# Staged operand preparation for the first projection pair, early tiles for the first two scan fetches, and a later dt task

A Trainium2 kernel in Tile, reviewed for correctness before it was run.

## The reference

~~~python
import jax, jax.numpy as jnp
from jax import lax
import numpy as np
D_MODEL = 1024
BATCH = 1
SEQ = 1024
DEPTH = 1
GM_WIDTH = D_MODEL
GM_GROUPS = 8
GM_GROUP_DIM = GM_WIDTH // GM_GROUPS
GM_CHUNK = 128
SSM_D_INNER = 2 * D_MODEL
SSM_HEAD_DIM = 64
SSM_HEADS = SSM_D_INNER // SSM_HEAD_DIM
SSM_GROUPS = 8
SSM_HEADS_PER_GROUP = SSM_HEADS // SSM_GROUPS
SSM_STATE = 128
SSM_CONV = 4
SSM_CHUNK = 128
SSM_CONV_DIM = SSM_D_INNER + 2 * SSM_GROUPS * SSM_STATE
N_BRANCH = 2
SPLITS = (
    GM_WIDTH,
    2 * GM_WIDTH,
    3 * GM_WIDTH,
    3 * GM_WIDTH + SSM_D_INNER,
    3 * GM_WIDTH + SSM_D_INNER + SSM_CONV_DIM,
    3 * GM_WIDTH + SSM_D_INNER + SSM_CONV_DIM + SSM_HEADS,
    3 * GM_WIDTH + SSM_D_INNER + SSM_CONV_DIM + SSM_HEADS + D_MODEL,
)
N_IN = 3 * GM_WIDTH + SSM_D_INNER + SSM_CONV_DIM + SSM_HEADS + N_BRANCH * D_MODEL
EPS = 1e-6
kernel_name = "hybrid_gmlp_ssd_gated_merge"
def rms_norm(x, w):
    xf = x.astype(jnp.float32)
    y = xf * lax.rsqrt(jnp.mean(xf * xf, axis=-1, keepdims=True) + EPS)
    return (y * w.astype(jnp.float32)).astype(x.dtype)
def layer_norm(x, w, b):
    xf = x.astype(jnp.float32)
    mu = jnp.mean(xf, axis=-1, keepdims=True)
    var = jnp.mean(jnp.square(xf - mu), axis=-1, keepdims=True)
    y = (xf - mu) * lax.rsqrt(var + EPS)
    return (y * w.astype(jnp.float32) + b.astype(jnp.float32)).astype(x.dtype)
def spatial_gating(u, v, ln_w, ln_b, w_s, b_s):
    b, s, _ = v.shape
    v = layer_norm(v, ln_w, ln_b)
    v = v.reshape(b, s // GM_CHUNK, GM_CHUNK, GM_GROUPS, GM_GROUP_DIM)
    mask = jnp.tril(jnp.ones((GM_CHUNK, GM_CHUNK), dtype=bool))
    w = jnp.where(mask[None], w_s, jnp.zeros_like(w_s))
    mixed = jnp.einsum('gts,bnsgd->bntgd', w, v) + b_s.T[None, None, :, :, None]
    return u * mixed.reshape(b, s, GM_WIDTH)
def causal_depthwise_conv(x, w, bias):
    k, ch = w.shape
    out = lax.conv_general_dilated(
        x, w[:, None, :], window_strides=(1,), padding=[(k - 1, 0)],
        dimension_numbers=('NWC', 'WIO', 'NWC'), feature_group_count=ch)
    return out + bias
def segsum_exp(a):
    t = a.shape[-1]
    cs = jnp.cumsum(a, axis=-1)
    diff = cs[..., :, None] - cs[..., None, :]
    mask = jnp.tril(jnp.ones((t, t), dtype=bool))
    return jnp.exp(jnp.where(mask, diff, -jnp.inf))
def ssd_scan(x, dt, a, bmat, cmat):
    b, s, h, p = x.shape
    q = SSM_CHUNK
    nc = s // q
    g, r, n = SSM_GROUPS, SSM_HEADS_PER_GROUP, SSM_STATE
    xd = (x * dt[..., None]).reshape(b, nc, q, g, r, p)
    adt = jnp.moveaxis((dt * a).astype(jnp.float32).reshape(b, nc, q, g, r), 2, -1)
    a_cs = jnp.cumsum(adt, axis=-1)
    bc = bmat.reshape(b, nc, q, g, n)
    cc = cmat.reshape(b, nc, q, g, n)
    decay = segsum_exp(adt)
    cb = jnp.einsum('bclgn,bcsgn->bcgls', cc, bc)
    y_diag = jnp.einsum('bcgls,bcgrls,bcsgrp->bclgrp', cb, decay, xd)
    decay_to_end = jnp.exp(a_cs[..., -1:] - a_cs)
    chunk_states = jnp.einsum('bcsgn,bcgrs,bcsgrp->bcgrpn', bc, decay_to_end, xd).astype(jnp.float32)
    chunk_decay = jnp.exp(a_cs[..., -1])
    def step(state, inp):
        cs, cd = inp
        return state * cd[..., None, None] + cs, state
    init = jnp.zeros((b, g, r, p, n), jnp.float32)
    _, prev_states = lax.scan(step, init, (jnp.moveaxis(chunk_states, 1, 0), jnp.moveaxis(chunk_decay, 1, 0)))
    prev_states = jnp.moveaxis(prev_states, 0, 1)
    y_off = jnp.einsum('bclgn,bcgrpn,bcgrl->bclgrp', cc, prev_states, jnp.exp(a_cs))
    return (y_diag + y_off).reshape(b, s, h, p).astype(x.dtype)
def hybrid_layer(x, c, ada_w, ada_b, norm_w, w_in, gm_ln_w, gm_ln_b, gm_ws, gm_bs,
                 conv_w, conv_b, dt_bias, a_log, d_skip, ssm_norm_w, w_proj_a, w_proj_b, w_out):
    b, s, _ = x.shape
    mod = jax.nn.silu(c) @ ada_w + ada_b
    shift, scale, gate = jnp.split(mod, 3, axis=-1)
    h = rms_norm(x, norm_w) * (1 + scale[:, None, :]) + shift[:, None, :]
    proj = h @ w_in
    gm_u, gm_v, gm_z, ssm_z, xbc, dt_raw, g_a, g_b = jnp.split(proj, SPLITS, axis=-1)
    y_a = spatial_gating(jax.nn.gelu(gm_u), jax.nn.gelu(gm_v), gm_ln_w, gm_ln_b, gm_ws, gm_bs) * jax.nn.silu(gm_z)
    xbc = jax.nn.silu(causal_depthwise_conv(xbc, conv_w, conv_b))
    xs, bm, cm = jnp.split(xbc, (SSM_D_INNER, SSM_D_INNER + SSM_GROUPS * SSM_STATE), axis=-1)
    dt = jax.nn.softplus((dt_raw + dt_bias).astype(jnp.float32))
    a = -jnp.exp(a_log.astype(jnp.float32))
    xh = xs.reshape(b, s, SSM_HEADS, SSM_HEAD_DIM)
    y_b = ssd_scan(xh, dt, a, bm.reshape(b, s, SSM_GROUPS, SSM_STATE), cm.reshape(b, s, SSM_GROUPS, SSM_STATE))
    y_b = y_b + xh * d_skip[:, None]
    yz = (y_b.reshape(b, s, SSM_D_INNER) * jax.nn.silu(ssm_z)).reshape(b, s, SSM_GROUPS, SSM_D_INNER // SSM_GROUPS)
    y_b = rms_norm(yz, ssm_norm_w.reshape(SSM_GROUPS, -1)).reshape(b, s, SSM_D_INNER)
    merged = jax.nn.sigmoid(g_a) * (y_a @ w_proj_a) + jax.nn.sigmoid(g_b) * (y_b @ w_proj_b)
    return x + gate[:, None, :] * (merged @ w_out)
def setup_inputs(seed: int = 0) -> dict:
    key = jax.random.key(seed)
    ks = jax.random.split(key, 24)
    nrm = jax.random.normal
    L, D = DEPTH, D_MODEL
    dt0 = jnp.exp(jax.random.uniform(ks[10], (L, SSM_HEADS), minval=np.log(1e-3), maxval=np.log(1e-1)))
    return {
        "x": nrm(ks[0], (BATCH, SEQ, D), jnp.float32),
        "c": nrm(ks[1], (BATCH, D), jnp.float32),
        "ada_w": nrm(ks[2], (L, D, 3 * D), jnp.float32) * D ** -0.5,
        "ada_b": 0.01 * nrm(ks[3], (L, 3 * D), jnp.float32),
        "norm_w": 1.0 + 0.1 * nrm(ks[4], (L, D), jnp.float32),
        "w_in": nrm(ks[5], (L, D, N_IN), jnp.float32) * D ** -0.5,
        "gm_ln_w": 1.0 + 0.1 * nrm(ks[6], (L, GM_WIDTH), jnp.float32),
        "gm_ln_b": 0.01 * nrm(ks[7], (L, GM_WIDTH), jnp.float32),
        "gm_ws": nrm(ks[8], (L, GM_GROUPS, GM_CHUNK, GM_CHUNK), jnp.float32) * GM_CHUNK ** -0.5,
        "gm_bs": 1.0 + 0.1 * nrm(ks[9], (L, GM_GROUPS, GM_CHUNK), jnp.float32),
        "conv_w": nrm(ks[11], (L, SSM_CONV, SSM_CONV_DIM), jnp.float32) * SSM_CONV ** -0.5,
        "conv_b": 0.01 * nrm(ks[12], (L, SSM_CONV_DIM), jnp.float32),
        "dt_bias": dt0 + jnp.log(-jnp.expm1(-dt0)),
        "a_log": jnp.log(jax.random.uniform(ks[13], (L, SSM_HEADS), minval=1.0, maxval=16.0)),
        "d_skip": 1.0 + 0.1 * nrm(ks[14], (L, SSM_HEADS), jnp.float32),
        "ssm_norm_w": 1.0 + 0.1 * nrm(ks[15], (L, SSM_D_INNER), jnp.float32),
        "w_proj_a": nrm(ks[16], (L, GM_WIDTH, D), jnp.float32) * GM_WIDTH ** -0.5,
        "w_proj_b": nrm(ks[17], (L, SSM_D_INNER, D), jnp.float32) * SSM_D_INNER ** -0.5,
        "w_out": nrm(ks[18], (L, D, D), jnp.float32) * D ** -0.5,
        "final_norm_w": 1.0 + 0.1 * nrm(ks[19], (D,), jnp.float32),
    }
def reference(x, c, ada_w, ada_b, norm_w, w_in, gm_ln_w, gm_ln_b, gm_ws, gm_bs, conv_w, conv_b,
              dt_bias, a_log, d_skip, ssm_norm_w, w_proj_a, w_proj_b, w_out, final_norm_w):
    for i in range(DEPTH):
        x = hybrid_layer(x, c, ada_w[i], ada_b[i], norm_w[i], w_in[i], gm_ln_w[i], gm_ln_b[i],
                         gm_ws[i], gm_bs[i], conv_w[i], conv_b[i], dt_bias[i], a_log[i], d_skip[i],
                         ssm_norm_w[i], w_proj_a[i], w_proj_b[i], w_out[i])
    return rms_norm(x, final_norm_w)
_drawn_inputs = setup_inputs
def setup_inputs(seed=0):
    import zlib
    import numpy as np
    out = dict(_drawn_inputs(seed))
    spreads = {}
    factors = {'ada_b': 5.493,
     'gm_ln_w': 3.422,
     'gm_ln_b': 39.527,
     'conv_b': 24.003,
     'd_skip': 20.294,
     'gm_bs': 2.72}
    for name, (base, spread) in spreads.items():
        noise = np.random.default_rng([zlib.crc32(name.encode()), seed]).standard_normal(out[name].shape)
        drawn = base * np.exp(spread * noise) if base else spread * noise
        out[name] = __import__('jax').numpy.asarray(drawn.astype(out[name].dtype))
    for name, factor in factors.items():
        out[name] = (out[name] * factor).astype(out[name].dtype)
    return out
~~~

## The kernel before

This version passed the check below.

Parts that the change does not touch are left out, as marked.

~~~python
from contextlib import ExitStack
import concourse.bass as bass
import concourse.tile as tile
from concourse import mybir
from concourse._compat import with_exitstack
from concourse.masks import make_identity
F32 = mybir.dt.float32
F32R = mybir.dt.float32r
I32 = mybir.dt.int32
AF = mybir.ActivationFunctionType
ALU = mybir.AluOpType
PSUM = bass.MemoryType.PSUM
DRAM = bass.MemoryType.DRAM
P = 128
D = 1024
S = 1024
KT = D // P
NCH = S // P
NG = 8
HPG = 4
NH = 32
HD = 64
EPS = 1e-6
COL_U, COL_V, COL_ZG = 0, 1024, 2048
COL_Z = 3072
COL_XBC = 5120
COL_DT = 9216
COL_GA, COL_GB = 9248, 10272
# ... lines 29 to 35 left out
):
    nc = tc.nc
    V, A, G, PE = nc.vector, nc.scalar, nc.gpsimd, nc.tensor
# ... lines 39 to 42 left out
    dram = ctx.enter_context(tc.tile_pool(name="dram", bufs=1, space=DRAM))
    def dt_(shape, name):
        return dram.tile(shape, F32, name=name, tag=name)
# ... lines 46 to 54 left out
    wb_d = [dram.tile([P, 5, 2, 512], F32, name=f"wb_d{k}", tag=f"wb_d{k}") for k in range(KT)]
    s_d = [dt_([P, 4, 6, 256], f"s_d{g}") for g in range(NG)]
    const = ctx.enter_context(tc.tile_pool(name="const", bufs=1))
    def cst(shape, name, dt=F32):
        return const.tile(shape, dt, name=name, tag=name)
# ... lines 60 to 104 left out
    hpool = tc.tile_pool(name="hpool", bufs=1, reuse_waits="tile")
    hp = hpool.__enter__()
    BN = ("b11", "b21", "t2", "t1", "t3", "b22", "t4")
    bop = {}
    for nm in BN:
        bop[nm] = [[hp.tile([P, 512], F32R, name=f"{nm}{v}{k}", tag=f"{nm}{v}{k}") for k in range(4)] for v in "hl"]
    KS = (0, 4, 1, 5, 2, 6, 3, 7)
    W0 = 288
    NB0 = 3
    ps0 = tc.tile_pool(name="ps0", bufs=1, space=PSUM)
    psum0 = ps0.__enter__()
    def ax(name, tag="pm"):
        return psum0.tile([P, 512], F32, name=name, tag=tag, bufs=1)
    hfs = {}
    def last_split(nm):
        hi, lo, t = bop[nm][0][3], bop[nm][1][3], hfs[{"t1": (3, 0), "t2": (7, 1), "t3": (3, 1), "t4": (7, 0)}[nm]]
        pin(A.copy(hi, t))
        pin(V.tensor_sub(lo, t, f32(hi)))
    w4pool = tc.tile_pool(name="w4pool", bufs=1, side="right", reuse_waits="tile")
    w4p = w4pool.__enter__()
    w4 = [w4p, 6]
    def wide(name, dt=F32):
        return w4[0].tile([P, S], dt, name=name, tag="w4", bufs=w4[1])
    with tc.tile_pool(name="p0", bufs=1, reuse_waits="tile") as p0:
        pxs = {(0, 0): ax("px0_0", "px")}
        pp = ax("pp")
        accw = [psum0.tile([P, 1024], F32, name=f"acc{i}", tag=f"acc{i}") for i in range(NB0)]
        accs = [[t[:, 0:512], t[:, 512:1024]] for t in accw]
        xt = [p0.tile([P, D], F32, name=f"x{t}", tag=f"x{t}") for t in range(NCH)]
        aw, wk = {}, {}
        pms, mds, hhs = {}, {}, {}
        def aw_tile(n):
            return p0.tile([P, KT, 2, P], F32, name=f"aw{n}", tag="aw", bufs=2)
# ... lines 138 to 144 left out
        pk = p0.tile([P, P], F32, name="pk", tag="pk")
        V.memset(pk, 0.0)
        scz = p0.tile([P, KT, 32], F32, name="scz", tag="scz")
        V.memset(scz, 0.0)
        pkb = p0.tile([P, 2, P], F32, name="pkb", tag="pkb")
# ... lines 150 to 161 left out
        def load_w0(n):
            k = KS[n]
            raw = p0.tile([P, W0], F32, name=f"w0r{n}", tag="w0r", bufs=2)
            hi = p0.tile([P, W0], F32R, name=f"w0h{n}", tag="w0h", bufs=2)
            lo = p0.tile([P, W0], F32R, name=f"w0l{n}", tag="w0l", bufs=2)
# ... lines 167 to 180 left out
        load_w0(1)
        at = 0
        for src, n in [(conv_b, 32), (ssm_norm_w, 16), (gm_ln_w, 8), (gm_ln_b, 8)]:
            load(pkb[at : at + n, 0], src[0].rearrange("(r q) -> r q", q=P))
            at += n
        load(pkb[:, 1], conv_w[0].rearrange("k (i q) -> (k i) q", q=P))
        def warm(n):
# ... lines 188 to 197 left out
        def matvec(n):
# ... lines 199 to 203 left out
            row = p0.tile([P, 256], F32, name=f"row{n}", tag="row", bufs=2)
            pin(V.tensor_copy(row, pm[:, 0:256]) if n == 0 else A.copy(row, pm[:, 0:256]))
            mds[n] = row
        def modulation(n):
# ... lines 208 to 210 left out
            md = p0.tile([P, 2], F32, name=f"md{n}", tag="md", bufs=3)
# ... lines 212 to 256 left out
        def t_parts(k):
            t_split("t3", k, hfs[k, 1])
            t_split("t4", k, hfs[k + 4, 0])
        def last_sums(step):
            b11, b12, b21, b22 = hfs[3, 0], hfs[3, 1], hfs.get((7, 0)), hfs.get((7, 1))
            if step == 0:
                V.tensor_sub(b11, b12, b11)
            elif step == 1:
                pin(V.tensor_sub(b12, b22, b12))
                pin(V.tensor_sub(b22, b22, b11))
                last_split("t1")
            else:
                pin(V.tensor_sub(b21, b21, b22))
# ... lines 270 to 280 left out
        sq0 = p0.tile([P, NCH], F32, name="sq0", tag="sq0")
        rs = p0.tile([P, NCH], F32, name="rs", tag="rs")
        junk = p0.tile([P, D], F32, name="junk", tag="junk")
# ... lines 284 to 346 left out
        for n in range(KT):
            todo = prepare(n + 1) if n + 1 < KT else {}
            for at, _ in enumerate(first_products(n), 1):
                if at == 1 and n + 2 < KT:
                    load_aw(n + 2)
                    load_w0(n + 2)
                if at == 1 and n == 1:
                    load(dtb, dt_bias.to_broadcast([P, NH]))
                    load(abc, a_log.to_broadcast([P, NH]))
                    load(dsk, d_skip.to_broadcast([P, NH]))
                if at in todo:
                    todo[at]()
                for f, kk in sums.get((n, at), ()):
                    f(kk)
                if at == 2 and 0 < n < KT - 1:
                    split_w0(n + 1)
                if n == 4 and at == 8:
                    small_parameters()
    wpool = tc.tile_pool(name="wpool", bufs=1, reuse_waits="tile")
    wp = wpool.__enter__()
    wspool = tc.tile_pool(name="wspool", bufs=1, reuse_waits="tile")
    wsp = wspool.__enter__()
    gmpool = tc.tile_pool(name="gmpool", bufs=1, side="right", reuse_waits="tile")
    gm = gmpool.__enter__()
    gxpool = tc.tile_pool(name="gxpool", bufs=1, side="right", reuse_waits="tile")
    gx = gxpool.__enter__()
    def first_gate(i):
        sg = wide(f"sg{i}")
        for h in range(2):
            pin(A.activation(sg[:, h * 512 : (h + 1) * 512], accs[i][h], AF.Tanh, scale=0.5))
        store(th_d[(i - 1) * P : i * P, :], sg)
    def first_dt():
        dtt = wide("dtt")[0:NH, :]
        for h in range(2):
            pin(V.tensor_copy(dtt[:, h * 512 : (h + 1) * 512], accs[0][h][0:NH, :]))
        store(dt_d, dtt)
    def bank(name):
        return psum.tile([P, 512], F32, name=name, tag="bk", bufs=8)
    tasks = []
    slot = [0]
    def later(delay, f, *a):
        tasks.append((slot[0] + delay, f, a))
    def run_tasks():
# ... lines 390 to 393 left out
            t[1](*t[2])
    def wt(name, tag, bufs, dt=F32R):
        return (wsp if tag == "ws" else wp).tile([P, 512], dt, name=name, tag=tag, bufs=bufs)
    def split(name, t, keep):
        hi, lo = wt(f"{name}h", "wh", 8), wt(f"{name}l", "wl", 8)
        keep(A.copy(hi, t))
        keep(V.tensor_sub(lo, t, f32(hi)))
        return hi, lo
    def pair_weights(name, c1, c2, pinned=False):
        a = {}
        for nm, col, k0 in (("11", c1, 0), ("21", c2, 0), ("22", c2, 4), ("12", c1, 4)):
            a[nm] = t = wt(f"a{nm}{name}", "ws", 8, F32)
            load(t.rearrange("p (k c) -> p k c", k=4),
                 w_in[k0 * P : (k0 + 4) * P, col : col + P].rearrange("(k p) c -> p k c", p=P))
        s1, s2, s4 = (wt(f"s{i}{name}", "ws", 8, F32) for i in (1, 2, 4))
        s3 = a["21"]
        parts = {"p1": a["11"], "p6": s2, "p7": s3, "p5": s1, "p4": a["22"], "p2": a["12"], "p3": s4}
        ops = {}
        def parts_of(*nms):
            for nm in nms:
                ops[nm] = split(f"{nm}{name}", parts[nm], pin if pinned else lambda i: i)
        if pinned:
            V.tensor_add(s1, s3, a["22"])
            V.tensor_sub(s2, s1, a["11"])
            parts_of("p1", "p2")
            last_split("t2")
            parts_of("p6")
            first_gate(2)
            parts_of("p5")
            last_split("t3")
            pin(V.tensor_sub(s3, a["11"], s3))
            parts_of("p7")
            first_gate(1)
            pin(V.tensor_sub(s4, a["12"], s2))
            parts_of("p3")
            last_split("t4")
            parts_of("p4")
            first_dt()
        else:
            G.tensor_add(s1, s3, a["22"])
            G.tensor_sub(s2, s1, a["11"])
            G.tensor_sub(s3, a["11"], s3)
            G.tensor_sub(s4, a["12"], s2)
            parts_of("p1", "p2", "p6", "p5", "p7", "p3", "p4")
        return ops
    def product(ps, l, bn, first=True):
        (lh, ll), (rh, rl) = l, bop[bn]
        for n, (lw, r) in enumerate(((lh, rh), (lh, rl), (ll, rh))):
            for k in range(4):
                pin(PE.matmul(ps, lw[:, k * P : (k + 1) * P], r[k], start=first and n + k == 0,
                              stop=n == 2 and k == 3, skip_group_check=not first))
        run_tasks()
    def pair(name, ops, done2, done1, after=None):
        keep = pin if after else lambda i: i
        after = after or (lambda n: None)
        def out(f, *a):
            with tc.high_priority():
                keep(f(*a))
        px = bank(f"x{name}")
        product(px, ops["p1"], "b11")
        c1 = first_c1 if name == "v0" else wide(f"c1{name}")
        out(A.copy, c1[:, 0:512], px)
        after(0)
        pz = bank(f"z{name}")
        product(pz, ops["p2"], "b21")
        out(V.tensor_add, c1[:, 0:512], c1[:, 0:512], pz)
        after(1)
        product(px, ops["p6"], "t2", False)
        out(A.copy, c1[:, 512:1024], px)
        after(2)
        py = bank(f"y{name}")
        product(py, ops["p5"], "t1")
        c2 = wide(f"c2{name}")
        out(A.copy, c2[:, 512:1024], py)
        after(3)
        product(px, ops["p7"], "t3", False)
        out(V.tensor_add, c2[:, 512:1024], c2[:, 512:1024], px)
        after(4)
        product(py, ops["p3"], "b22", False)
        out(V.tensor_add, c1[:, 512:1024], c1[:, 512:1024], py)
        done1(c1)
        product(px, ops["p4"], "t4", False)
        out(A.copy, c2[:, 0:512], px)
        done2(c2)
    bsb = gm.tile([P, D], F32, name="bsb", tag="bsb")
    first_c1 = gx.tile([P, S], F32, name="c1v0", tag="wst")
    wst = None
    bst = gx.tile([P, NCH, NG, 6], F32, name="bst", tag="bst")
    mv = gx.tile([P, NCH, 2], F32, name="mv", tag="mv")
    vr = gx.tile([P, 3, NCH], F32, name="vr", tag="vr")
    def dt_part1():
        dtt = wide("dtt2")[0:NH, :]
        load(dtt, dt_d)
        sm1 = wide("sm1").rearrange("p (a n) -> p a n", a=4)
        sm2 = wide("sm2").rearrange("p (a n) -> p a n", a=4)
        later(2, dt_part1a, dtt, sm1, sm2)
    def dt_part1a(dtt, sm1, sm2):
        v3 = lambda t: t.rearrange("p (a b) -> p a b", a=NCH)
# ... lines 492 to 500 left out
        A.activation(e, e, AF.Exp, scale=-1.0)
        later(2, dt_part1b, e, q, pl, dtr, dth, adt)
    def dt_part1b(e, q, pl, dtr, dth, adt):
        V.tensor_scalar_add(q, e, 2.0)
# ... lines 505 to 507 left out
        V.tensor_scalar_mul(pl, q, 1.0 / 19)
        later(2, dt_part1c, e, q, pl, dtr, dth, adt, (17, 15, 13, 11))
    def dt_part1c(e, q, pl, dtr, dth, adt, ms):
        for m in ms:
            V.scalar_tensor_tensor(pl, pl, 1.0 / m, q, op0=ALU.add, op1=ALU.mult)
        if ms[-1] == 11:
            later(2, dt_part1c, e, q, pl, dtr, dth, adt, (9, 7, 5, 3))
        else:
            later(2, dt_part1d, e, pl, dtr, dth, adt)
    def dt_part1d(e, pl, dtr, dth, adt):
        v3 = lambda t: t.rearrange("p (a b) -> p a b", a=NCH)
# ... lines 519 to 525 left out
        V.tensor_scalar_mul(dthq, dth, 2.0)
        later(4, dt_part2, dth, adt)
    def dt_part2(dth, adt):
        n = NCH * NH
# ... lines 530 to 536 left out
        V.tensor_mul(dde, dde, dthq)
        later(3, dt_part3)
    def dt_part3():
        act = wide("act")[0:NH, :]
# ... lines 541 to 546 left out
        for g in range(NG):
            store(acs_d[g].rearrange("s h t -> h s t"),
                  act[HPG * g : HPG * (g + 1), :].rearrange("h (s t) -> h s t", s=4))
    def mix_weights():
        load(bsb, gm_bs.rearrange("g t -> (g t)").unsqueeze(0).to_broadcast([P, D]))
        wsn = wide("wsn").rearrange("p (g s) -> p g s", g=NG)
        load(wsn, gm_ws.rearrange("g t s -> t g s"))
        G.affine_select(out=wsn, in_=wsn, compare_op=ALU.is_ge, fill=0.0, base=0,
                        pattern=[[0, NG], [-1, P]], channel_multiplier=1)
        later(4, mix_weights2, wsn)
    def mix_weights2(wsn):
        nonlocal wst
        wst = gx.tile([P, NG, P], F32, name="wst", tag="wst")
        for q in range(2):
# ... lines 561 to 563 left out
            V.tensor_copy(wst[:, q * 4 : q * 4 + 4, :], pw.rearrange("p (a b) -> p a b", a=4))
        later(3, mix_weights3)
    def mix_weights3():
        for q in range(2):
# ... lines 568 to 575 left out
    def gate_part(ks):
# ... lines 577 to 585 left out
        if ks[-1] == KT - 1:
            gb = gm.tile([P, D], F32, name="gb", tag="bsb")
            load(gb, ada_b[:, 2048:3072].to_broadcast([P, D]))
            later(3, gate_part2, gb)
    def gate_part2(gb):
        for n in range(2):
# ... lines 592 to 596 left out
        for k in range(KT):
            later(7 + 11 * k, gated_weights, gb, k)
    def gated_weights(gb, k):
        w = wide(f"wog{k}")
# ... lines 601 to 603 left out
    WB = {"p5": 0, "p7": 1, "p6": 2, "p3": 3, "p4": 4}
    quarters = [(k, j) for k in range(KT) for j in range(4)]
    wbr = {}
    def wb_load(i):
        k, j = quarters[i]
        wbr[i] = raw = pre.tile([P, 4, P], F32, name=f"wbr{i}", tag="wbr", bufs=2)
        for k0, t in ((k, raw[:, 0:4:3]), (k + KT, raw[:, 1:3])):
            load(t, w_proj_b[k0 * P : (k0 + 1) * P, :].rearrange("p (b j c) -> p j b c", b=2, j=4)[:, j])
    def wb_parts(i, name, at, n, t):
        hl = pre.tile([P, n, 2, P], F32R, name=f"{name}{i}", tag=name)
        A.copy(hl[:, :, 0], t)
        later(1, wb_low, i, hl, at, n, t)
    def wb_low(i, hl, at, n, t):
        k, j = quarters[i]
        V.tensor_sub(hl[:, :, 1], t, f32(hl[:, :, 0]))
        store(wb_d[k][:, at : at + n, :, j * P : (j + 1) * P], f32(hl))
    def wb_quarter(i):
        if i + 1 < len(quarters):
            wb_load(i + 1)
        wb_parts(i, "wba", 4, 1, wbr[i][:, 2:3])
        later(1, wb_sums, i)
    def wb_sums(i):
        raw = wbr.pop(i)
# ... lines 627 to 633 left out
    def v_done(g):
        def done(cv):
            A.activation(cv, cv, AF.Gelu_apprx_tanh)
            vn = wide(f"vn{g}")
            later(3 if g < 6 else 2, v_natural, g, cv, vn, 0)
            later(4 if g < 6 else 3, v_natural, g, cv, vn, 1)
        return done
    def v_natural(g, cv, vn, q):
# ... lines 642 to 725 left out
    for i in range(2, 16, 2):
        gpairs.append((f"g{i}", gcol(i), gcol(i + 1), gate_done(i), gate_done(i + 1), None))
    for g in range(NG):
        jobs.append(convs.pop(0))
        jobs.append((f"uz{g}", COL_ZG + g * P, COL_U + g * P, zg_done(g), u_done(g), g))
    light = [p for q in zip(light, gpairs[:5] + [None] * 3) for p in q if p]
    n_l = len(light)
    while convs or light:
        if convs:
            jobs.append(convs.pop(0))
        take = 2 if len(light) > len(convs) else 1
        for _ in range(take if convs or len(light) < 3 else len(light)):
            if light:
                jobs.append(light.pop(0))
    tail = gpairs[5:]
    def fac(t, g, s):
        return t.rearrange("p (c h) -> p c h", h=NH)[:, 2 * s : 2 * s + 2, HPG * g : HPG * (g + 1)]
    NSET = 5
    nstep, nst = [0], [0]
    class Group:
        def __init__(self, g):
            self.g, self.pre, self.st, self.yz, self.y = g, {}, None, {}, {}
        def fetch(self, s):
            g, nm = self.g, f"{self.g}_{s}"
            n = nstep[0] % NSET
            nstep[0] += 1
            pool, b = (p2r, 2) if n < 2 else (p2q, NSET - 2)
            dcy = pool.tile([P, HPG, 2, P], F32, name=f"dcy{nm}", tag="dcy", bufs=b)
            load(dcy.rearrange("p h i l -> p (h i l)"),
                 acs_d[g, s].rearrange("h t -> (h t)").unsqueeze(0).to_broadcast([P, HPG * 256]))
            sl = pool.tile([P, 6, 256], F32, name=f"sl{nm}", tag="sl", bufs=b)
            load(sl, s_d[g][:, s])
            if n < 2:
                ea = p2r.tile([P, 2, 256], F32, name=f"ea{nm}", tag="ea", bufs=2)
            else:
                ea = turn(ea_r, f"ea{nm}", F32).rearrange("p (j t) -> p j t", j=2)
            self.pre[s] = (sl, dcy, ea)
        def decay(self, s):
            g = self.g
            sl, dcy, ea = self.pre[s]
            for hh in range(2):
                A.activation(ea[hh * HD : (hh + 1) * HD],
                             dcy.rearrange("p (j e) i l -> p e j (i l)", e=2)[hh * HD : (hh + 1) * HD, hh], AF.Exp)
            d8 = dcy.rearrange("p h i l -> p (h i) l")
            G.affine_select(out=d8, in_=d8, compare_op=ALU.is_ge, fill=-1e30, base=0,
                            pattern=[[0, 2 * HPG], [1, P]], channel_multiplier=-1)
            sub = fac(nacs, g, s)
            for i in range(2):
                for h in range(HPG):
                    A.activation(dcy[:, h, i, :], dcy[:, h, i, :], AF.Exp, bias=sub[:, i, h : h + 1])
        def prep(self, s):
            g, nm = self.g, f"{self.g}_{s}"
            sl, dcy, ea = self.pre[s]
            px, pc = bank(f"px{nm}"), bank(f"pc{nm}")
            for i in range(2):
                tsl = slice(i * P, (i + 1) * P)
                mm(pc[:, i * P : (i + 1) * P], sl[:, 1, tsl], sl[:, 0, tsl])
                tp(pc[:, 256 + i * P : 256 + (i + 1) * P], sl[:, 1, tsl], ident)
                tp(px[:, i * 256 : i * 256 + P], sl[:, 2, tsl], ident)
                tp(px[:, i * 256 + P : i * 256 + 256], sl[:, 3, tsl], ident)
            x4 = px.rearrange("p (i h w) -> p i h w", i=2, h=HPG)
            xs = []
            for v, f in (("xd", dthq), ("xe", dde)):
                t = p2x.tile([P, 512], F32, name=f"{v}{nm}", tag=v, bufs=3)
                V.tensor_tensor(t.rearrange("p (i h w) -> p i h w", i=2, h=HPG), x4,
                                fac(f, g, s).unsqueeze(3).to_broadcast([P, 2, HPG, HD]), op=ALU.mult)
                xs.append(t)
            d3 = dcy.rearrange("p h i l -> p h (i l)")
            V.tensor_tensor(d3, d3, pc[:, 0:256].unsqueeze(1).to_broadcast([P, HPG, 256]), op=ALU.mult)
            bn = p2x.tile([P, 256], F32, name=f"bn{nm}", tag="bn", bufs=3)
            A.copy(bn, pc[:, 256:512])
            self.pre[s] = (sl, dcy, bn, xs[0], xs[1], ea)
        def front(self, s):
            g, nm = self.g, f"{self.g}_{s}"
            sl, dcy, bn, xd, xe, ea = self.pre[s]
            v3 = lambda t: t.rearrange("p (h w) -> p h w", h=HPG)
            yi = bank(f"yi{nm}")
            for i in range(2):
                for h in range(HPG):
                    j, hh = h // 2, h % 2
                    mm(yi[hh * HD : (hh + 1) * HD, j * 256 + i * P : j * 256 + (i + 1) * P],
                       xd[:, i * 256 + h * HD : i * 256 + (h + 1) * HD], dcy[:, h, i, :])
            sp = bank(f"sp{nm}")
            self.y[s] = yi
# ... lines 810 to 812 left out
            for i in range(2 if s < NCH // 2 - 1 else 1):
                pool, tag, b = st_r[nst[0] % 4 if nst[0] % 4 < 3 else 2]
                nst[0] += 1
                s2 = pool.tile([P, 512 if pool is hp else 256], F32, name=f"st{nm}_{i}", tag=tag, bufs=b)[:, 0:256]
                if self.st is None:
                    V.tensor_copy(s2, sp[:, 0:256])
                else:
                    G.tensor_mul(v3(s2), v3(self.st),
                                 fac(cd, g, s)[:, i].unsqueeze(2).to_broadcast([P, HPG, HD]))
                    V.tensor_add(s2, s2, sp[:, i * 256 : (i + 1) * 256])
                self.st = s2
                self.sts.append(s2)
        def back(self, s):
            sl = self.pre[s][0]
            yn = bank(f"yn{self.g}_{s}")
            for i in range(2):
                if self.sts[i] is not None:
                    for j in range(2):
                        mm(yn[:, j * 256 + i * P : j * 256 + (i + 1) * P], self.sts[i][:, j * P : (j + 1) * P],
                           sl[:, 0, i * P : (i + 1) * P])
            self.evacuate(s, self.y.pop(s), yn)
            if s % 2:
                self.post(s // 2)
        def evacuate(self, s, yi, yn):
            g, nm = self.g, f"{self.g}_{s}"
            sl, ea = self.pre[s][0], self.pre[s][5]
            if s % 2 == 0:
                self.yz[s // 2] = p2r.tile([P, 2, 512], F32, name=f"yz{nm}", tag="w4", bufs=4)
            yz = self.yz[s // 2][:, :, (s % 2) * 256 : (s % 2 + 1) * 256]
            y1 = turn(y1_r, f"y1{nm}", F32).rearrange("p (j t) -> p j t", j=2)
            for j in range(2):
                V.scalar_tensor_tensor(y1[:, j], sl[:, 2 + j], dskt[:, 2 * g + j : 2 * g + j + 1],
                                       yi[:, j * 256 : (j + 1) * 256], op0=ALU.mult, op1=ALU.add)
            m = turn(ym_r, f"ym{nm}", F32).rearrange("p (j t) -> p j t", j=2)
            t0 = 0 if s else P
            V.tensor_tensor(m[:, :, t0:], yn.rearrange("p (j l) -> p j l", j=2)[:, :, t0:], ea[:, :, t0:], op=ALU.mult)
            G.tensor_add(y1[:, :, t0:], y1[:, :, t0:], m[:, :, t0:])
            G.tensor_mul(yz, y1, sl[:, 4:6])
        def post(self, q):
            g = self.g
# ... lines 853 to 855 left out
            if g < NG - 2 or q == 0:
                later(5, self.squares, yz, [yz[:, j] for j in range(2)])
                later(17, self.post2, q, yz[:, 0])
            else:
                sq = [turn(r, f"sq{g}", F32) for r in (y1_r, ym_r)]
                later(1, self.squares, yz, sq, pin)
                later(9, self.post2, q, sq[0])
        def squares(self, yz, sq, keep=lambda i: i):
            for j in range(2):
                keep(A.activation(sq[j], yz[:, j], AF.Square))
            keep(G.tensor_add(sq[0], sq[0], sq[1]))
        def post2(self, q, sq):
# ... lines 868 to 873 left out
            if q == 1:
                c8 = slice(g * NCH, (g + 1) * NCH)
                G.tensor_tensor(ssq[:, c8], ssq[:, c8], nhalf, op=ALU.pow)
                if g < NG - 2:
                    later(8, self.post3)
        def post3(self):
            g = self.g
            pr = rows_bank[0](f"pr{g}")
            tp(pr[0:NCH, 0:P], ssq[:, g * NCH : (g + 1) * NCH], ident)
            row = (cwt, tri)[g % 2][0:NCH, :]
            V.tensor_copy(row, pr[0:NCH, 0:P])
            store(rs_d[g].rearrange("o (c p) -> (o c) p", p=P), row)
    groups = [Group(g) for g in range(NG)]
    rows_bank = [bank]
    order = [(2 * r + j, s) for r in range(NG // 2) for s in range(4) for j in range(2)]
    done_f, done_d = [0], [0]
    def fetch(n):
        while done_f[0] < min(n, len(order)):
            g, s = order[done_f[0]]
            groups[g].fetch(s)
            done_f[0] += 1
    def decays(n):
        while done_d[0] < min(n, len(order)):
            g, s = order[done_d[0]]
            groups[g].decay(s)
            done_d[0] += 1
    def start_ssd():
        fetch(2)
        for n in range(2):
            later(3, decays, n + 1)
            g, s = order[n]
            later(12 + n, groups[g].prep, s)
    def stats():
        v_stats()
        mix_load(0)
    later(200, dt_part1)
    later(9, mix_weights)
    for i in range(4):
        later(145 + 14 * i, gate_part, [2 * i, 2 * i + 1])
    yas, was, war, ya_raw, ya_tags = [], {}, {}, {}, {}
    room = [f"{nm}{v}{k}" for nm in BN for v in "hl" for k in range(4)]
    def take(name, tag=None, dt=F32R):
        return hp.tile([P, 512], dt, name=name, tag=tag or room.pop(0))
    def ring(n):
        return [room.pop(0) for _ in range(n)], [0]
    def turn(r, name, dt=F32R):
        tags, at = r
        at[0] += 1
        return take(name, tags[(at[0] - 1) % len(tags)], dt)
    def ya_load(k):
        ya_tags[k] = tags = [room.pop(0) for _ in range(4)]
        yh, yl = ([take(f"y{v}{k}{i}", tags[2 * n + i]) for i in range(2)] for n, v in enumerate("hl"))
        for i in range(2):
            load(f32(yl[i]), ya_d[k][:, i * 512 : (i + 1) * 512])
        ya_raw[k] = yh, yl
    def ya_operand(k):
        yh, yl = ya_raw[k]
        for i in range(2):
            pin(A.copy(yh[i], f32(yl[i])))
            pin(V.tensor_sub(yl[i], f32(yl[i]), f32(yh[i])))
        yas.append((yh, yl))
    war_r, wah_r, wal_r = [], [], []
    def wa_load(dd):
# ... lines 937 to 949 left out
    def beside(n):
        if n == 0:
            ya_load(0)
            ya_load(1)
        elif n == 1:
            for r, c in ((war_r, 2), (wah_r, 2), (wal_r, 2)):
                r.append(ring(c))
            wa_load(0)
            more = [room.pop(0) for _ in range(2)]
            room.extend(more)
        elif n < 5:
            ya_load(2 * n - 2)
            ya_load(2 * n - 1)
# ... lines 963 to 969 left out
    held = []
    NPRE = 22
    pre = None
    ops = pair_weights(*todo[0][:3], pinned=True)
    ps0.__exit__(None, None, None)
    ps1 = tc.tile_pool(name="ps1", bufs=1, space=PSUM, reuse_waits="tile")
    psum = ps1.__enter__()
    p2r = None
    for n, (name, _, _, d1, d2, g) in enumerate(todo):
        if n == 4:
            later(5, stats)
        if n == NPRE:
            gxpool.__exit__(None, None, None)
            prepool = tc.tile_pool(name="prepool", bufs=1, side="right", reuse_waits="tile")
            pre = prepool.__enter__()
            wb_load(0)
            for i in range(len(quarters)):
                later(2 + 40 * i // 10, wb_quarter, i)
        if n == len(jobs):
            while tasks:
                run_tasks()
            prepool.__exit__(None, None, None)
            gmpool.__exit__(None, None, None)
            w4pool.__exit__(None, None, None)
            p2rpool = tc.tile_pool(name="p2r", bufs=1, side="right", reuse_waits="tile")
            p2r = p2rpool.__enter__()
            w4[:] = [p2r, 4]
        if n + 1 < len(todo):
            nxt = pair_weights(*todo[n + 1][:3])
        if n + 2 == len(todo):
            wspool.__exit__(None, None, None)
            p2xpool = tc.tile_pool(name="p2x", bufs=1, side="right", reuse_waits="tile")
            p2x = p2xpool.__enter__()
            start_ssd()
        if g is not None:
            later(1, mix, g)
            if g + 1 < NG:
                later(7, mix_load, g + 1)
        if n + 1 == len(todo):
            pair(name, ops, lambda t: held.append((d2, t)), lambda t: held.append((d1, t)), beside)
        else:
            pair(name, ops, d2, d1)
        ops = nxt
    wpool.__exit__(None, None, None)
    p2qpool = tc.tile_pool(name="p2q", bufs=1, side="right", reuse_waits="tile")
    p2q = p2qpool.__enter__()
    def proj_a():
        for dd in range(KT):
            if dd + 2 < KT:
                wa_load(dd + 2)
            ths, pms = [], []
            for h in range(2):
                th = turn(tha_r, f"tha{dd}_{h}", F32)
                load(th, th_d[dd * P : (dd + 1) * P, h * 512 : (h + 1) * 512])
                ths.append(th)
                pms.append(bank(f"pma{dd}_{h}"))
            for k in range(KT):
                wh, wl = was[dd][k // 4]
                yh, yl = yas[k]
                ks = slice(k % 4 * P, (k % 4 + 1) * P)
                for n, (lw, r) in enumerate(((wh, yh), (wh, yl), (wl, yh))):
                    for h in range(2):
                        mm(pms[h], lw[:, ks], r[h], k + n == 0, k == KT - 1 and n == 2)
                    yield
                if k == 1 and dd + 1 < KT:
                    wa_block(dd + 1)
            keep = pin if dd == KT - 1 else lambda i: i
            for h in range(2):
                keep(V.scalar_tensor_tensor(ths[h], ths[h], 1.0, pms[h], op0=ALU.add, op1=ALU.mult))
# ... lines 1039 to 1085 left out
    def banks(name, c):
        return [psb.tile([P, 512], F32, name=f"{name}{j}", tag=f"b{c}{j}") for j in range(4)]
    big_r = [0]
    def big(name, dt=F32):
        pool, tag, b = ((p2r, "dcy", 2), (p2q, "dcy", 3), (p2q, "dcy", 3), (p2q, "dcy", 3), (p2r, "w4", 4),
                        (p2r, "w4", 4), (p2r, "dcy", 2), (p2r, "w4", 4), (p2r, "w4", 4))[big_r[0] % 9]
        big_r[0] += 1
        return pool.tile([P, S], dt, name=name, tag=tag, bufs=b)
    tags_of = {}
    def slot_tile(name, dt=F32):
        tag = room.pop(0)
        t = hp.tile([P, 512], dt, name=name, tag=tag)
# ... lines 1098 to 1102 left out
    def gate_slot(name):
        n_gate[0] += 1
        pool, tag, b = ((p2x, "xd", 3), (p2x, "xe", 3), (p2r, "ea", 2), (p2x, "xd", 3), (p2x, "xe", 3), (p2x, "xd", 3),
                        (p2x, "xe", 3), (p2r, "ea", 2))[n_gate[0] % 8]
        return pool.tile([P, 512], F32, name=name, tag=tag, bufs=b)
    first, rest = room[:3], room[10:21]
# ... lines 1109 to 1118 left out
    def y_norm(n, h):
        t = yt[n, h]
        V.scalar_tensor_tensor(t, t, snw[:, n : n + 1], rbs[n // 2, h], op0=ALU.mult, op1=ALU.mult)
    units = [(nm, k) for nm in ("p1", "p2", "p5", "p3", "p6", "p7", "p4") for k in range(KT)]
    aops, bops, raws = {}, {}, {}
    fresh = {"p1": (0, 0), "p2": (KT, 0), "p5": (0, 1), "p3": (KT, 1)}
    def loads(u):
        nm, k = units[u]
# ... lines 1127 to 1136 left out
    def operands(u):
        nm, k = units[u]
        if nm in fresh:
            n, h = fresh[nm]
            y_norm(n + k, h)
        b11, b12 = yt[k, 0], yt.get((k, 1))
        b21, b22 = yt.get((KT + k, 0)), yt.get((KT + k, 1))
        t = {"p1": b11, "p2": b21, "p5": b12, "p3": b22, "p6": b12, "p7": b11, "p4": b21}[nm]
        if nm == "p5":
            V.tensor_sub(b12, b12, b11)
        elif nm == "p6":
            V.tensor_sub(b12, b22, b12)
            give(f"yn{KT + k}_1")
        elif nm == "p7":
            V.tensor_sub(b11, b12, b11)
        hi, lo = turn(bh_r, f"{nm}bh{k}"), turn(bl_r, f"{nm}bl{k}")
# ... lines 1153 to 1160 left out
        if nm == "p6":
            V.tensor_sub(b21, b21, b12)
        elif nm == "p7":
            give(f"yn{k}_0")
            give(f"yn{k}_1")
        elif nm == "p4":
            give(f"yn{KT + k}_0")
    def multiply(u, ps):
        nm, k = units[u]
        first = nm in ("p1", "p2", "p5")
        a, (bh, bl) = aops.pop(u), bops.pop(u)
        for j in range(4):
# ... lines 1173 to 1185 left out
    def m_slot(name):
        if m_sl:
            if not places:
                pool, b = m_sl.pop(0)
                t = pool.tile([P, 3, 512], F32R, name=f"m{name}", tag="sl", bufs=b)
                places.extend(t[:, i] for i in range(3))
            return places.pop(0)
        return places.pop(0) if places else slot_tile(name, F32R)
    m_sl = [(p2r, 2), (p2q, 3), (p2q, 3), (p2q, 3), (p2r, 2)]
    GATES = {"p5": (0, 0), "p6": (0, 1), "p7": (4, 1), "p4": (4, 0)}
    def merged(b, h, c, name):
# ... lines 1197 to 1205 left out
    LEAD, LOAD = 4, 6
# ... lines 1207 to 1220 left out
    ps3 = tc.tile_pool(name="ps3", bufs=1, space=PSUM, reuse_waits="tile")
    psb = ps3.__enter__()
    wo, wor = {}, {}
    KO = (4, 5, 6, 7, 0, 1, 2, 3)
# ... lines 1225 to 1235 left out
    for u, (nm, k) in enumerate(units):
        if k == 0:
            if nm == "p1":
                psy = banks("yp2", "y")
                psx = banks("x", "x")
                rows_bank[0] = lambda name: psy[int(name[2:]) - 6]
            elif nm == "p5":
                psy = banks(f"y{nm}", "y")
            elif nm == "p6":
                room.extend(rb_r[0])
            ps = psy if nm in ("p2", "p5", "p3") else psx
        multiply(u, ps)
        ahead(u)
        if nm == "p1" and k in (4, 5):
            groups[NG - 6 + k].post3()
        if k % 2 and nm in GATES:
            gate_load(GATES[nm][0] + k // 2, GATES[nm][1])
        if nm in ("p7", "p4") and k % 2 == 0:
            n = k // 2 + (4 if nm == "p4" else 0)
            kept = 2 * (16 - len(mhl)) - len(places) - 3 * len(m_sl)
            if len(room) >= 4 + kept and len(wor) + len(wo) < KT:
                wo_load(KO[len(wor) + len(wo)])
        if nm == "p4" and k % 2 and wor:
            wo_parts(next(iter(wor)))
        if k % 2 and more and nm not in ("p2", "p5"):
# ... lines 1261 to 1289 left out
    ps4 = ctx.enter_context(tc.tile_pool(name="ps4", bufs=1, space=PSUM, reuse_waits="tile"))
    def pj_tile(name):
        return ps4.tile([P, 1024], F32, name=name, tag="pj", bufs=2)
    def one(name):
        return ps4.tile([P, 512], F32, name=name, tag="one", bufs=4)
# ... lines 1295 to 1308 left out
    def ask_x(t):
        xrs[t] = p2q.tile([P, S], F32, name=f"xr{t}", tag="dcy", bufs=3)
# ... lines 1311 to 1314 left out
    fnw = p2r.tile([P, D], F32, name="fnw", tag="w4", bufs=4)
# ... lines 1316 to 1321 left out
    for n, t in enumerate(tiles):
# ... lines 1323 to 1326 left out
        r = p2r.tile([P, S], F32, name=f"r{t}", tag="dcy", bufs=2)
# ... lines 1328 to 1361 left out
_INS = ["x", "c", "ada_w", "ada_b", "norm_w", "w_in", "gm_ln_w", "gm_ln_b", "gm_ws", "gm_bs", "conv_w", "conv_b",
        "dt_bias", "a_log", "d_skip", "ssm_norm_w", "w_proj_a", "w_proj_b", "w_out", "final_norm_w"]
_OUTS = [((1, 1024, 1024), "float32")]
def kernel(**inputs):
# ... lines 1366 to 1372 left out
    for name in _INS:
        a = _np.ascontiguousarray(inputs[name])
        arrays[f"in_{name}_dram"] = a
        args.append(nc.dram_tensor(f"in_{name}_dram", a.shape, _mybir.dt.from_np(a.dtype), kind="ExternalInput").ap())
    for i, (shape, dtype) in enumerate(_OUTS):
        dt = _mybir.dt.from_np(_np.dtype(dtype))
        args.append(nc.dram_tensor(f"out_{i}_dram", shape, dt, kind="ExternalOutput").ap())
# ... lines 1380 to 1385 left out
~~~

## The change

The first pair used to have the splits of all seven of its weight operands and the drains of the phase-0 accumulators traced before its first product. The change keeps only p1, p2 and p6 up front. It hands the rest to `pair` as a `stage` callback, so each later split, gate activation and dt copy runs between products on otherwise idle engine time. It also creates the first two `sl` and `dcy` tiles as soon as `p2r` opens, which fixes their place in that pool, and starts the dt chain 16 slots later.

~~~diff
--- before.py
+++ after.py
@@ -417,19 +417,25 @@
             V.tensor_sub(s2, s1, a["11"])
             parts_of("p1", "p2")
             last_split("t2")
             parts_of("p6")
-            first_gate(2)
-            parts_of("p5")
-            last_split("t3")
-            pin(V.tensor_sub(s3, a["11"], s3))
-            parts_of("p7")
-            first_gate(1)
-            pin(V.tensor_sub(s4, a["12"], s2))
-            parts_of("p3")
-            last_split("t4")
-            parts_of("p4")
-            first_dt()
+            def stage(n):
+                if n == 0:
+                    first_gate(2)
+                    parts_of("p5")
+                    last_split("t3")
+                elif n == 1:
+                    pin(V.tensor_sub(s3, a["11"], s3))
+                    parts_of("p7")
+                    first_gate(1)
+                elif n == 2:
+                    pin(V.tensor_sub(s4, a["12"], s2))
+                    parts_of("p3")
+                    last_split("t4")
+                elif n == 3:
+                    parts_of("p4")
+                    first_dt()
+            ops["after"] = stage
         else:
             G.tensor_add(s1, s3, a["22"])
             G.tensor_sub(s2, s1, a["11"])
             G.tensor_sub(s3, a["11"], s3)
@@ -749,12 +755,15 @@
             g, nm = self.g, f"{self.g}_{s}"
             n = nstep[0] % NSET
             nstep[0] += 1
             pool, b = (p2r, 2) if n < 2 else (p2q, NSET - 2)
-            dcy = pool.tile([P, HPG, 2, P], F32, name=f"dcy{nm}", tag="dcy", bufs=b)
+            at = nstep[0] - 1
+            dcy = (early[1][at].rearrange("p (h i l) -> p h i l", h=HPG, i=2) if at < 2 else
+                   pool.tile([P, HPG, 2, P], F32, name=f"dcy{nm}", tag="dcy", bufs=b))
             load(dcy.rearrange("p h i l -> p (h i l)"),
                  acs_d[g, s].rearrange("h t -> (h t)").unsqueeze(0).to_broadcast([P, HPG * 256]))
-            sl = pool.tile([P, 6, 256], F32, name=f"sl{nm}", tag="sl", bufs=b)
+            sl = (early[0][at].rearrange("p (r t) -> p r t", r=6) if at < 2 else
+                  pool.tile([P, 6, 256], F32, name=f"sl{nm}", tag="sl", bufs=b))
             load(sl, s_d[g][:, s])
             if n < 2:
                 ea = p2r.tile([P, 2, 256], F32, name=f"ea{nm}", tag="ea", bufs=2)
             else:
@@ -905,9 +914,9 @@
             later(12 + n, groups[g].prep, s)
     def stats():
         v_stats()
         mix_load(0)
-    later(200, dt_part1)
+    later(216, dt_part1)
     later(9, mix_weights)
     for i in range(4):
         later(145 + 14 * i, gate_part, [2 * i, 2 * i + 1])
     yas, was, war, ya_raw, ya_tags = [], {}, {}, {}, {}
@@ -993,8 +1002,10 @@
             w4pool.__exit__(None, None, None)
             p2rpool = tc.tile_pool(name="p2r", bufs=1, side="right", reuse_waits="tile")
             p2r = p2rpool.__enter__()
             w4[:] = [p2r, 4]
+            early = [[p2r.tile([P, w], F32, name=f"{t}{m}", tag=t, bufs=2) for m in range(2)]
+                     for t, w in (("sl", 6 * 256), ("dcy", HPG * 256))]
         if n + 1 < len(todo):
             nxt = pair_weights(*todo[n + 1][:3])
         if n + 2 == len(todo):
             wspool.__exit__(None, None, None)
@@ -1007,9 +1018,9 @@
                 later(7, mix_load, g + 1)
         if n + 1 == len(todo):
             pair(name, ops, lambda t: held.append((d2, t)), lambda t: held.append((d1, t)), beside)
         else:
-            pair(name, ops, d2, d1)
+            pair(name, ops, d2, d1, ops.get("after"))
         ops = nxt
     wpool.__exit__(None, None, None)
     p2qpool = tc.tile_pool(name="p2q", bufs=1, side="right", reuse_waits="tile")
     p2q = p2qpool.__enter__()
~~~

## The check

The check is the build for the chip, then a run in the instruction-level simulator with its race detector on. The run must end, and the outputs must be finite and agree with the reference within bounds. The ways it can end:

A. it passes
B. a data race: two accesses to the same memory (SBUF, PSUM or DRAM) that nothing orders, a PSUM bank conflict among them
C. a semaphore race: a wait that different increments can meet, or an increment or clear that is not ordered with a wait and can change what the wait sees
D. deadlock or hang: instructions wait on each other for ever, whether the build finds the cycle, the simulator stops, or the run times out
E. NaN or inf turns up in an output or on the way
F. wrong values: finite, but they differ from the reference by more than the check allows
G. a read of memory that was never written or still holds another tile's data, or an access out of bounds
H. the build refuses the kernel: no space, an operand or instruction that the hardware rules do not allow, or a check of the builder such as low-precision accumulation
I. the chip stops the program with an error

## The review, before the run

**Order of tracing.** At n = 0 the loop runs `nxt = pair_weights(*todo[n + 1][:3])` first. Only then does it run `pair(name, ops, d2, d1, ops.get("after"))`. All of the second pair's weight work (primed names below) is therefore traced before stages 0 to 3 of the first pair. Previously the first pair had finished with its raw weights by that point. Tiles of one tag take slots in code order of first write, so both weight rings need recounting.

**Ring `ws`, 8 slots.**
- The first pair writes a11, a21, a22, a12, s1 and s2, which makes 6. `s4` is not written until stage 2.
- The second pair's a11' and a21' fill slots 7 and 8. a22' and a12' must then wait for releases from the first pair.
- s1 is freed by the p5 split in stage 0.
- a11 is freed by `V.tensor_sub(s3, a["11"], s3)` in stage 1.
- a21, which is s3, is freed by the p7 split in stage 1.
- a12 and s2 are freed by the s4 subtraction in stage 2.
- a22 is freed by the p4 split in stage 3.

**Ring `wh` (and `wl`), 8 slots.** The code order of first writes is now p1, p2, p6, then p1', p2', p6', p5', p7', p3', p4', and only then the first pair's p5, p7, p3, p4. The first pair's p5 therefore cannot take a slot before p2' and p4' are written. p2' reads a12' and p4' reads a22'.

**The circle.** a22' and a12' wait for `ws` releases. The s1 release waits for p5. p5 waits behind p2' and p4', which wait for a12' and a22'. Ignoring the pins, stage 1 could run its s3 subtraction early and free a11. That is one slot, enough for a22', and a12' is still stuck. a21 needs p7, which is behind p5 in `wh`. a12 and s2 need s4, which is behind s4' in `ws`.

Even three early releases (s1, a11, a21) would not suffice. a22, a12 and s2 would hold 3 slots, and a11', a21', a22', a12' and s1' would hold the other 5. s2' would then have none. No second-pair tile can retire before s2': s2' itself reads s1' and a11', s4' reads a12' together with s2', and p6' precedes p7' and p4', the last readers of a21' and a22', in `wh`.

**Steady state for comparison.** Later pairs also wait on products traced afterwards. Their raw tiles, however, are fully split inside their own `pair_weights`, so `ws` needs no split traced later. That explains why the earlier version built.

**PSUM, second suspicion.** `ps0.__exit__` still follows `pair_weights` directly, yet `first_gate(2)`, `first_gate(1)` and `first_dt` now read `accs` after `ps1` has opened. `ps0` fills all 8 banks: px, pm and three two-bank accumulators. If banks follow tag order, `yv0` falls on acc0's first bank and is written by p5 before stage 3 reads acc0.

If acc0's release counts that late reader, there is a second circle. The acc0 copy is pinned behind the p4 low split, which needs the p4 high copy, pinned behind `out(A.copy, c2[:, 512:1024], py)`. That copy needs the p5 product, which needs the bank. If the release does not count it, this is a stale read or a refusal.

**Checked and found safe.**
- Operand order: t3 and p5 come from stage 0, p7 from stage 1, p3 and t4 from stage 2, and p4 from stage 3. Each precedes its product.
- `stage(4)` does nothing, and later pairs get `None` from `ops.get("after")`.
- Early tiles: 6·256 and 4·256 columns match the old shapes, tags and `bufs=2`. Both rearranges are contiguous views, and `early` is assigned at n = `len(jobs)` before `start_ssd` fetches.
- `later(216, dt_part1)`: the chain ends well before the flush at n = `len(jobs)`. Its pressure on the six `w4` slots cannot be fully counted from the shown lines.
- Arithmetic is unchanged, so numerics carry little risk.

**Least trusted place:** the deferred splits in `stage`, traced behind the next pair's `ws` and `wh` tiles.

A 6%, B 3%, C 1%, D 74%, E 1%, F 2%, G 6%, H 6%, I 1%.

Forecast: D.

## The result

The version deadlocked.

~~~text
DeadlockException: Deadlock detected!
  line 1391, in kernel: with _tile.TileContext(nc, schedule_with_timeline_sim=True) as tc:
~~~

## The repair

A later version passed the same check. Against the failing version:

~~~diff
--- before.py
+++ after.py
@@ -388,58 +388,60 @@
         tasks.append((slot[0] + delay, f, a))
     def run_tasks():
         slot[0] += 1
         due = [t for t in tasks if t[0] <= slot[0]]
         for t in due:
             tasks.remove(t)
             t[1](*t[2])
     def wt(name, tag, bufs, dt=F32R):
         return (wsp if tag == "ws" else wp).tile([P, 512], dt, name=name, tag=tag, bufs=bufs)
-    def split(name, t, keep):
-        hi, lo = wt(f"{name}h", "wh", 8), wt(f"{name}l", "wl", 8)
-        keep(A.copy(hi, t))
-        keep(V.tensor_sub(lo, t, f32(hi)))
-        return hi, lo
     def pair_weights(name, c1, c2, pinned=False):
         a = {}
         for nm, col, k0 in (("11", c1, 0), ("21", c2, 0), ("22", c2, 4), ("12", c1, 4)):
             a[nm] = t = wt(f"a{nm}{name}", "ws", 8, F32)
             load(t.rearrange("p (k c) -> p k c", k=4),
                  w_in[k0 * P : (k0 + 4) * P, col : col + P].rearrange("(k p) c -> p k c", p=P))
         s1, s2, s4 = (wt(f"s{i}{name}", "ws", 8, F32) for i in (1, 2, 4))
         s3 = a["21"]
-        parts = {"p1": a["11"], "p6": s2, "p7": s3, "p5": s1, "p4": a["22"], "p2": a["12"], "p3": s4}
+        parts = {"p1": a["11"], "p2": a["12"], "p6": s2, "p5": s1, "p7": s3, "p3": s4, "p4": a["22"]}
         ops = {}
         def parts_of(*nms):
             for nm in nms:
-                ops[nm] = split(f"{nm}{name}", parts[nm], pin if pinned else lambda i: i)
+                if nm not in ops:
+                    ops[nm] = wt(f"{nm}{name}h", "wh", 8), wt(f"{nm}{name}l", "wl", 8)
+                (hi, lo), t, keep = ops[nm], parts[nm], pin if pinned else lambda i: i
+                keep(A.copy(hi, t))
+                keep(V.tensor_sub(lo, t, f32(hi)))
         if pinned:
             V.tensor_add(s1, s3, a["22"])
             V.tensor_sub(s2, s1, a["11"])
+            for nm in parts:
+                ops[nm] = wt(f"{nm}{name}h", "wh", 8), wt(f"{nm}{name}l", "wl", 8)
             parts_of("p1", "p2")
             last_split("t2")
             parts_of("p6")
+            first_gate(2)
+            first_gate(1)
+            first_dt()
             def stage(n):
                 if n == 0:
-                    first_gate(2)
                     parts_of("p5")
                     last_split("t3")
                 elif n == 1:
                     pin(V.tensor_sub(s3, a["11"], s3))
                     parts_of("p7")
-                    first_gate(1)
                 elif n == 2:
                     pin(V.tensor_sub(s4, a["12"], s2))
                     parts_of("p3")
+                elif n == 3:
                     last_split("t4")
-                elif n == 3:
                     parts_of("p4")
-                    first_dt()
+                    seconds.append(pair_weights(*todo[1][:3]))
             ops["after"] = stage
         else:
             G.tensor_add(s1, s3, a["22"])
             G.tensor_sub(s2, s1, a["11"])
             G.tensor_sub(s3, a["11"], s3)
             G.tensor_sub(s4, a["12"], s2)
             parts_of("p1", "p2", "p6", "p5", "p7", "p3", "p4")
         return ops
     def product(ps, l, bn, first=True):
@@ -970,19 +972,19 @@
             ya_load(2 * n - 2)
             ya_load(2 * n - 1)
         if n == 4:
             for k in range(2):
                 ya_operand(k)
             wa_block(0)
             for k in range(2, 6):
                 ya_operand(k)
     todo = jobs + tail
-    held = []
+    held, seconds = [], []
     NPRE = 22
     pre = None
     ops = pair_weights(*todo[0][:3], pinned=True)
     ps0.__exit__(None, None, None)
     ps1 = tc.tile_pool(name="ps1", bufs=1, space=PSUM, reuse_waits="tile")
     psum = ps1.__enter__()
     p2r = None
     for n, (name, _, _, d1, d2, g) in enumerate(todo):
         if n == 4:
@@ -999,34 +1001,34 @@
                 run_tasks()
             prepool.__exit__(None, None, None)
             gmpool.__exit__(None, None, None)
             w4pool.__exit__(None, None, None)
             p2rpool = tc.tile_pool(name="p2r", bufs=1, side="right", reuse_waits="tile")
             p2r = p2rpool.__enter__()
             w4[:] = [p2r, 4]
             early = [[p2r.tile([P, w], F32, name=f"{t}{m}", tag=t, bufs=2) for m in range(2)]
                      for t, w in (("sl", 6 * 256), ("dcy", HPG * 256))]
-        if n + 1 < len(todo):
+        if 0 < n < len(todo) - 1:
             nxt = pair_weights(*todo[n + 1][:3])
         if n + 2 == len(todo):
             wspool.__exit__(None, None, None)
             p2xpool = tc.tile_pool(name="p2x", bufs=1, side="right", reuse_waits="tile")
             p2x = p2xpool.__enter__()
             start_ssd()
         if g is not None:
             later(1, mix, g)
             if g + 1 < NG:
                 later(7, mix_load, g + 1)
         if n + 1 == len(todo):
             pair(name, ops, lambda t: held.append((d2, t)), lambda t: held.append((d1, t)), beside)
         else:
             pair(name, ops, d2, d1, ops.get("after"))
-        ops = nxt
+        ops = nxt if n else seconds.pop()
     wpool.__exit__(None, None, None)
     p2qpool = tc.tile_pool(name="p2q", bufs=1, side="right", reuse_waits="tile")
     p2q = p2qpool.__enter__()
     def proj_a():
         for dd in range(KT):
             if dd + 2 < KT:
                 wa_load(dd + 2)
             ths, pms = [], []
             for h in range(2):
~~~

## Which parts matter

Each of these was run through the same check:

- the repair without its part at lines 397 to 401 (from `def split(name, t, keep):`) of the failing version: passed the check
- the repair without its part at lines 1008 to 1023 (from `if n + 1 < len(todo):`) of the failing version: deadlocked ("DeadlockException: Deadlock detected! / Tile a22v2_959 (needed by I-960, InstDMACopy from kernel.py::68) is waiting for a slot of tag 'ws' of pool 'wspool' (bufs=8); all of that tag's slots are held by a11v0_904, a11v2_955, a12v0_910, a21v0_906, a21v2_957, a22v0_908, s1v0_912, s2v0_913. / If the tiles on a line above must be live at the same time, raise bufs= for their tag or give some of them another tag.")
- only the part of the repair at lines 410 to 414 (from `parts = {"p1": a["11"], "p6": s2, "p7": s3, "p5": s1, "p4": a["22"], "`) of the failing version: deadlocked, as before
- only the part of the repair at lines 418 to 423 (from `parts_of("p1", "p2")`) of the failing version: deadlocked, as before
- only the part of the repair at lines 429 to 429 (from `first_gate(1)`) of the failing version: deadlocked, as before
- only the part of the repair at lines 433 to 979 (from `last_split("t4")`) of the failing version: deadlocked, as before

## Why

The fault is an order of tracing. In the failing version `pair_weights` for the first pair (v0) returns after p1, p2, t2 and p6. The remaining splits sit in `stage`, which runs only inside `pair`. At n = 0 the loop still runs `nxt = pair_weights(*todo[n + 1][:3])` first and `pair(name, ops, d2, d1, ops.get("after"))` afterwards.

In code order there are three blocks:
1. v0's front part.
2. All of the second pair's (v2's) weight work.
3. v0's products with stages 0 to 3.

Tag `ws` has 8 slots. Block 1 writes a11, a21, a22, a12, s1 and s2 of v0, which is six. s4 is first written in stage 2. Block 2 takes the last two slots with a11v2 and a21v2, and the load of a22v2 needs a ninth.

All six v0 tiles have their last reader in block 3:
- s1 in the p5 split (stage 0);
- a11 in the s3 subtraction and a21 in the p7 split (stage 1);
- a12 and s2 in the s4 subtraction (stage 2);
- a22 in the p4 split (stage 3).

So a22v2, earlier in code, waits for tiles whose last readers come later in code. Being later would not by itself be fatal, but those readers, a11's apart, write tiles that come behind v2's in `wh` or `ws`. v0's p5 writes `wh` tiles that follow v2's seven `wh` tiles in code. v2's p2 reads a12v2, which comes behind a22v2 in `ws`. a11's reader, the s3 subtraction, needs no new slot, but freeing a11 would seat only a22v2, and a11v0 is still a holder in the message below. That closes the circle. a11v2 and a21v2 cannot leave either: s1v2 reads a21v2 together with a22v2, and s2v2 needs s1v2 before it can read a11v2.

The failing version's message names no tile. The run of the repair without its loop part does. There a22v2 waits for `ws`, held by exactly those six v0 tiles plus a11v2 and a21v2.

That variant calls `pair_weights` for v2 twice, and the numbers point to the loop's call. Tiles and instructions seem to share one count, since I-960 follows a22v2_959. Between s2v0_913 and a11v2_955 lie 41 numbers, too few for the 48 matmuls of the four products traced before stage 3.

The cure is in two places. `if 0 < n < len(todo) - 1:` stops the early call, and `seconds.append(pair_weights(*todo[1][:3]))` makes it in stage 3, after the p4 split. `ops = nxt if n else seconds.pop()` hands the result on. By then every v0 raw tile has its last reader earlier in code, and v0's seven `wh` pairs come before v2's. This removes the circle; it does not hide it. The run without the loop part shows that part is needed. The part at 433 to 979 alone, which leaves the loop's early call in place, deadlocked.

Restoring `split` (lines 397 to 401) passed, so its removal is irrelevant. The `early` tiles and `later(216, dt_part1)` are unchanged in the passing version, so they were not the fault.

The runs do not settle whether the earlier `first_gate` and `first_dt` calls, the `wh` tiles made in advance, or the later `last_split("t4")` are also needed. The gate moves without the loop part still deadlocked, on `ws`. So the late PSUM reads are not required for the deadlock. Whether they would cause a second one is not run. The loop part plus the `seconds` lines, with the gates left in `stage`, is also not run. That the `wh` order is what holds p5 back is read from the code, since no message names `wh`.

## On a chip

No program reached the chip: the error is raised while the kernel is built, at `with _tile.TileContext(nc, schedule_with_timeline_sim=True) as tc:`. If the same circle were issued as semaphore waits it would hang there, since the Trainium skill's "Debugging Trainium Hangs" lists an unsatisfiable set of waits as a cause of kernel hangs; this was not run.

## The review in hindsight

The review was right in letter and cause. The deciding step was its first: "All of the second pair's weight work (primed names below) is therefore traced before stages 0 to 3 of the first pair." From there it recounted `ws`: six first-pair tiles, a11' and a21' in slots 7 and 8, and a22' without one. The message of the run without the loop part lists the same waiter and the same eight holders.

It also asked whether the second pair could get by on early releases, and showed that even s1, a11 and a21 together would leave s2' without a slot. Its allowance "Ignoring the pins, stage 1 could run its s3 subtraction early and free a11" was not realised in that run, where a11v0 is still a holder. The review had marked it as a supposition, so the argument stands. Comparing with the steady state, where raw tiles are "fully split inside their own `pair_weights`", explained why the version before the change built.

The PSUM suspicion was kept conditional, and the runs neither confirm nor clear it.

## What to carry to other kernels

When work is deferred into a callback, list what the code traces between the old place and the new one, and recount every tag that both sides use. A tile whose last reader moves behind another block's first writes of the same tag may hold its slot throughout that block. Check also whether the deferred work needs slots of a second tag that the block in between takes first. Here, moving the next pair's weight work behind the deferred splits was a part the repair could not do without.
